# Last layer's folded Fourier branch: regrouped PSUM accumulation in the channel and token transforms

A Trainium2 kernel in Tile, reviewed for correctness before it was run.

## The reference

~~~python
import math
import jax, jax.numpy as jnp
from jax import lax
import numpy as np
D_MODEL = 2048
BATCH = 1
SEQ = 256
DEPTH = 2
N_HEADS = 8
N_KV_HEADS = 2
HEAD_DIM = 128
GQA_GROUP = N_HEADS // N_KV_HEADS
ATTN_WIDTH = N_HEADS * HEAD_DIM
KV_WIDTH = N_KV_HEADS * HEAD_DIM
Q_BLOCK = 128
ROPE_THETA = 10000.0
ROPE_PAIRS = HEAD_DIM // 4
N_FOURIER_GROUPS = 8
FOURIER_GROUP_CH = 128
FOURIER_WIDTH = N_FOURIER_GROUPS * FOURIER_GROUP_CH
OFF_Q = 0
OFF_K = OFF_Q + ATTN_WIDTH
OFF_V = OFF_K + KV_WIDTH
OFF_F = OFF_V + KV_WIDTH
OFF_GA = OFF_F + FOURIER_WIDTH
OFF_GF = OFF_GA + D_MODEL
IN_WIDTH = OFF_GF + D_MODEL
D_FF = 5632
CONV_W = 3
N_META = 16
GRID_W = 64
NORM_EPS = 1e-6
kernel_name = "hybrid_gqa_fourier_convffn_encoder"
def _rmsnorm(x, g):
    xf = x.astype(jnp.float32)
    y = xf * lax.rsqrt(jnp.mean(xf * xf, axis=-1, keepdims=True) + NORM_EPS)
    return (y * g.astype(jnp.float32)).astype(x.dtype)
def _rope_half(x, cos, sin):
    x1, x2 = jnp.split(x, 2, axis=-1)
    c = cos[:, None, :]
    s = sin[:, None, :]
    return jnp.concatenate([x1 * c - x2 * s, x1 * s + x2 * c], axis=-1)
def _rope_2d(x, cos_r, sin_r, cos_c, sin_c):
    half = HEAD_DIM // 2
    return jnp.concatenate([_rope_half(x[..., :half], cos_r, sin_r),
                            _rope_half(x[..., half:], cos_c, sin_c)], axis=-1)
def _attend_block(qb, k, v):
    scale = 1.0 / math.sqrt(HEAD_DIM)
    s = jnp.einsum('bqkgd,bskd->bkgqs', qb, k, preferred_element_type=jnp.float32) * scale
    p = jax.nn.softmax(s, axis=-1).astype(v.dtype)
    return jnp.einsum('bkgqs,bskd->bqkgd', p, v)
def _dwconv3_centred(u, w, b):
    up = jnp.pad(u, ((0, 0), (1, 1), (0, 0)))
    return up[:, :-2] * w[0] + up[:, 1:-1] * w[1] + up[:, 2:] * w[2] + b
def setup_inputs(seed: int = 0) -> dict:
    key = jax.random.key(seed)
    ks = jax.random.split(key, 16)
    f32 = jnp.float32
    n = lambda k, shape, fan_in: jax.random.normal(k, shape, f32) * (fan_in ** -0.5)
    return {
        "x": jax.random.normal(ks[0], (BATCH, SEQ, D_MODEL), f32),
        "meta_tokens": jax.random.normal(ks[1], (N_META, D_MODEL), f32),
        "norm_mix": 1.0 + 0.05 * jax.random.normal(ks[2], (DEPTH, D_MODEL), f32),
        "norm_ffn": 1.0 + 0.05 * jax.random.normal(ks[3], (DEPTH, D_MODEL), f32),
        "w_in": n(ks[4], (DEPTH, D_MODEL, IN_WIDTH), D_MODEL),
        "b_gate": 0.02 * jax.random.normal(ks[5], (DEPTH, 2 * D_MODEL), f32),
        "q_norm": 1.0 + 0.05 * jax.random.normal(ks[6], (DEPTH, HEAD_DIM), f32),
        "k_norm": 1.0 + 0.05 * jax.random.normal(ks[7], (DEPTH, HEAD_DIM), f32),
        "w_attn_br": n(ks[8], (DEPTH, ATTN_WIDTH, D_MODEL), ATTN_WIDTH),
        "w_four": n(ks[9], (DEPTH, FOURIER_WIDTH, D_MODEL), FOURIER_WIDTH),
        "w_out": n(ks[10], (DEPTH, D_MODEL, D_MODEL), D_MODEL),
        "w_up": n(ks[11], (DEPTH, D_MODEL, 2 * D_FF), D_MODEL),
        "w_conv": n(ks[12], (DEPTH, CONV_W, D_FF), CONV_W),
        "b_conv": 0.02 * jax.random.normal(ks[13], (DEPTH, D_FF), f32),
        "w_down": n(ks[14], (DEPTH, D_FF, D_MODEL), D_FF),
    }
def reference(x, meta_tokens, norm_mix, norm_ffn, w_in, b_gate, q_norm, k_norm,
              w_attn_br, w_four, w_out, w_up, w_conv, b_conv, w_down):
    B, n_tok, D = x.shape
    ROWS = n_tok // GRID_W
    L = n_tok + N_META
    n_blocks = n_tok // Q_BLOCK
    f32 = jnp.float32
    rows = jnp.repeat(jnp.arange(ROWS, dtype=f32), GRID_W)
    cols = jnp.tile(jnp.arange(GRID_W, dtype=f32), ROWS)
    zeros_meta = jnp.zeros((N_META,), f32)
    pos_r = jnp.concatenate([zeros_meta, rows])
    pos_c = jnp.concatenate([zeros_meta, cols])
    inv_freq = 1.0 / (ROPE_THETA ** (jnp.arange(ROPE_PAIRS, dtype=f32) / ROPE_PAIRS))
    ang_r = pos_r[:, None] * inv_freq[None, :]
    ang_c = pos_c[:, None] * inv_freq[None, :]
    cos_r, sin_r = jnp.cos(ang_r).astype(x.dtype), jnp.sin(ang_r).astype(x.dtype)
    cos_c, sin_c = jnp.cos(ang_c).astype(x.dtype), jnp.sin(ang_c).astype(x.dtype)
    meta = jnp.broadcast_to(meta_tokens.astype(x.dtype)[None], (B, N_META, D))
    h_stream = jnp.concatenate([meta, x], axis=1)
    for i in range(DEPTH):
        h = _rmsnorm(h_stream, norm_mix[i])
        proj = h @ w_in[i]
        q = proj[..., OFF_Q:OFF_K].reshape(B, L, N_HEADS, HEAD_DIM)
        k = proj[..., OFF_K:OFF_V].reshape(B, L, N_KV_HEADS, HEAD_DIM)
        v = proj[..., OFF_V:OFF_F].reshape(B, L, N_KV_HEADS, HEAD_DIM)
        f = proj[..., OFF_F:OFF_GA]
        gates = proj[..., OFF_GA:] + b_gate[i]
        g_attn = jax.nn.sigmoid(gates[..., :D])
        g_four = jax.nn.sigmoid(gates[..., D:])
        q = _rope_2d(_rmsnorm(q, q_norm[i]), cos_r, sin_r, cos_c, sin_c)
        k = _rope_2d(_rmsnorm(k, k_norm[i]), cos_r, sin_r, cos_c, sin_c)
        q = q.reshape(B, L, N_KV_HEADS, GQA_GROUP, HEAD_DIM)
        o_meta = _attend_block(q[:, :N_META], k, v).reshape(B, N_META, ATTN_WIDTH)
        q_blocks = q[:, N_META:].reshape(B, n_blocks, Q_BLOCK, N_KV_HEADS, GQA_GROUP, HEAD_DIM)
        q_blocks = jnp.moveaxis(q_blocks, 1, 0)
        o_real = lax.map(lambda qb: _attend_block(qb, k, v), q_blocks)
        o_real = jnp.moveaxis(o_real, 0, 1).reshape(B, n_tok, ATTN_WIDTH)
        attn = jnp.concatenate([o_meta, o_real], axis=1)
        a_br = attn @ w_attn_br[i]
        fg = f.reshape(B, L, N_FOURIER_GROUPS, FOURIER_GROUP_CH).astype(jnp.float32)
        fr = jnp.fft.fft2(fg, axes=(1, 3), norm="ortho").real.astype(x.dtype)
        s_br = fr.reshape(B, L, FOURIER_WIDTH) @ w_four[i]
        merged = g_attn * a_br + g_four * s_br
        h_stream = h_stream + merged @ w_out[i]
        h2 = _rmsnorm(h_stream, norm_ffn[i])
        up = h2 @ w_up[i]
        u_gate = _dwconv3_centred(up[..., :D_FF], w_conv[i], b_conv[i])
        u_val = up[..., D_FF:]
        h_stream = h_stream + (jax.nn.silu(u_gate) * u_val) @ w_down[i]
    return h_stream[:, N_META:]
_drawn_inputs = setup_inputs
def setup_inputs(seed=0):
    import zlib
    import numpy as np
    out = dict(_drawn_inputs(seed))
    spreads = {}
    factors = {'b_gate': 8.0, 'q_norm': 8.0, 'k_norm': 8.0, 'b_conv': 4.121}
    for name, (base, spread) in spreads.items():
        noise = np.random.default_rng([zlib.crc32(name.encode()), seed]).standard_normal(out[name].shape)
        drawn = base * np.exp(spread * noise) if base else spread * noise
        out[name] = __import__('jax').numpy.asarray(drawn.astype(out[name].dtype))
    for name, factor in factors.items():
        out[name] = (out[name] * factor).astype(out[name].dtype)
    return out
~~~

## The kernel before

This version passed the check below.

Parts that the change does not touch are left out, as marked.

~~~python
import math
from contextlib import ExitStack
import numpy as np
import concourse.bass as bass
import concourse.tile as tile
from concourse import mybir
from concourse._compat import with_exitstack
F32 = mybir.dt.float32
F32R = mybir.dt.float32r
AF = mybir.ActivationFunctionType
ALU = mybir.AluOpType
AX = mybir.AxisListType
P = 128
D = 2048
NM = 16
SEQ = 256
T = NM + SEQ
DEPTH = 2
KT = D // P
HD = 128
NH = 8
NKV = 2
NG = 8
DFF = 5632
FT = DFF // P
EPS = 1e-6
ROPE_THETA = 10000.0
GRID_W = 64
CW = 4
MG = 2
FF_SPLIT = (24, 20)
SETS = (12, 8)
NQ = sum(SETS)
KS = 2 * NQ
# ... lines 35 to 37 left out
NV = KT // 2
VSETS = ([8, 9, 10, 11, 4, 5, 6, 7], [14, 18, 15, 19, 12, 16, 13, 17])
VPAIRS = {i: (s, c) for s, v in enumerate(VSETS) for c, i in enumerate(v)}
FIRSTS = [sum(SETS[:i]) for i in range(len(SETS))]
PRODUCTS = [v for s in range(len(VSETS)) for v in _seven(s, 0, NV)] + [v for i, n in enumerate(SETS) for v in _seven(len(VSETS) + i, FIRSTS[i], n)]
UP_ORDER = [0, 1, 2, 3] + [i for v in VSETS for i in v[4:] + v[:4]] + list(range(NQ, FT // MG))
HOME = {}
# ... lines 45 to 47 left out
BEGIN = {(s, 0) for s in range(len(VSETS))} | {(i + len(VSETS), q) for i, q in enumerate(FIRSTS)}
END = {(s, NV - 1) for s in range(len(VSETS))} | {(i + len(VSETS), q + n - 1) for i, (q, n) in enumerate(zip(FIRSTS, SETS))}
DUE = ((0, 0), (7, 0), (43, 96), (62, 112), (64, 112), (98, 196), (100, 196), (118, 252), (120, 252))
TAIL_ORDER = (2, 3, 0, 1)
F0 = 1536
CS = T
LOW = 60
X_PAD, X_AT = 192, (11, 61)
G_AT, G_PAD = 59, 128
M_AT, M_PAD = ((43, 39), (21, 17)), (60, 22)
Q_AT, Q_PAD = (((59,), (63,)), ((61, 45), (57, 57))), (((76,), (84,)), ((62, 46), (62, 62)))
A_PAD, O_AT, D_AT = 48, 16, 15
def _branch(text):
    return tuple((t[:-1], int(t[-1])) for t in text.split())
BRANCH_ORDER = (
# ... lines 63 to 65 left out
BRANCH = ("ga", "gf", "s", "a", "o")
HC = 64
HC1 = HC + 1
PRE = (4, 7, 10, 13)
TH = T // 2 + 2
BLK = ((0, 16), (16, 144), (144, 272))
C_COS, C_SIN, C_MASK = 0, T, 2 * T
C_ID = 3 * T
C_CC = C_ID + P
C_SC = C_CC + HC1
C_BR = C_SC + HC1
C_GM = C_BR + 2 * TH
C_N = C_GM + NG
P_NM = 0
P_NF = P_NM + DEPTH * KT
P_BG = P_NF + DEPTH * KT
P_QN = P_BG + DEPTH * 2 * KT
P_KN = P_QN + DEPTH
P_CW = P_KN + DEPTH
P_CB = P_CW + DEPTH * 3 * FT
P_N = P_CB + DEPTH * FT
def _constants():
# ... lines 88 to 102 left out
    ang = 2.0 * np.pi * ((j[:, None] * j[None, :]) % P) / P
    cc = (np.cos(ang) / math.sqrt(P))[:, :HC1]
    sc = (np.sin(ang) / math.sqrt(P))[:, :HC1]
    sc[:, 0] = sc[:, HC] = 0.0
    n = np.arange(T)
    angl = 2.0 * np.pi * ((n[:, None] * n[None, :]) % T) / T
# ... lines 109 to 115 left out
    br = np.tile(br.reshape(NM, 2 * TH), (NG, 1))
    gm = (np.arange(P)[:, None] // NM == np.arange(NG)[None, :]).astype(np.float64)
    consts = np.concatenate([cos, sin, mask, eye, cc, sc, br, gm], 1).astype(f32)
    bmat = np.concatenate([b0, b1], 1).astype(f32)
    return np.ascontiguousarray(consts), np.ascontiguousarray(bmat)
def _consts_fold():
    j, c = np.arange(HC), np.arange(HC1)
    cc = np.cos(2.0 * np.pi * ((j[:, None] * c[None, :]) % P) / P) / math.sqrt(P)
    sc = np.sin(2.0 * np.pi * ((j[:, None] * c[None, :]) % P) / P) / math.sqrt(P)
    sc[:, 0] = sc[:, HC] = 0.0
    sc[0] = 0.0
    two = lambda m: np.kron(np.eye(2), m)
    sg = np.zeros((P, CW, 2, HC1))
    sa = np.zeros((P, 2, HC1))
    gq = np.zeros((P, CW))
    gm = (np.arange(P)[:, None] // 32 == np.arange(CW)[None, :]).astype(np.float64)
    for r in range(2 * NG):
        g, m = r % NG // 2, r % 2
        sg[r, g, m] = sa[r, m] = (-1.0) ** c / math.sqrt(P)
        gq[r, g] = 1.0
    a = np.concatenate([two(cc), two(sc), sa.reshape(P, -1), gq, gm], 1)
    return np.ascontiguousarray(a.astype(np.float32)), np.ascontiguousarray(sg.reshape(P, -1)[:2 * NG].astype(np.float32))
def _rep(ap, n):
    return ap.unsqueeze(1).to_broadcast([ap.shape[0], n, ap.shape[1]])
@with_exitstack
def encoder_kernel(ctx, tc, xT, params, consts, bmat, cfold, csign, w_fl, w_f64c, w_in, w_abr, w_four, w_f64, w_out, w_up, w_down, w_vn, w_dn, w_dt, out):
    nc = tc.nc
    per = ctx.enter_context(tc.tile_pool(name="per", bufs=1))
    wp = ctx.enter_context(tc.tile_pool(name="wp", bufs=3))
    psum = ctx.enter_context(tc.tile_pool(name="psum", bufs=4, space=bass.MemoryType.PSUM))
    dram = ctx.enter_context(tc.tile_pool(name="dram", bufs=1, space=bass.MemoryType.DRAM))
    fw = dram.tile([2 * KT, P, CW, MG * P], F32, name="fw")
    fwl = dram.tile([len(PRE), P, CW, MG * P], F32R, name="fwl")
    ft = dram.tile([4, NQ, P, CW, MG * P], F32, name="ft")
    fv = [dram.tile([4, NV, P, CW, MG * P], F32, name=f"fv{i}") for i in range(len(VSETS))]
    IN_F, IN_K, IN_V, IN_Q, IN_GA, IN_GF = 6, 4, 5, 0, 10, 18
    order = []
    for l in range(DEPTH):
        def g(w, mg, k0, k1):
            return [(w[l, mg, c], CW) for c in range(k0 // CW, k1 // CW)]
        if l == 0:
            f01 = [g(w_in, IN_F + i, 0, KT) for i in range(2)]
            order.append(((l, "f01"), [ch for pr in zip(*f01) for ch in pr]))
            for i in range(2, 4):
                order.append(((l, "f", i), g(w_in, IN_F + i, 0, KT)))
# ... lines 161 to 221 left out
    RAW, LOOK = 4, 2
# ... lines 223 to 226 left out
    def load_raw(i):
        src, n = chunks[i]
        assert i not in summed or summed[i] in ready_sums
        if i in small_w:
            assert "r64" not in st
            st["r64"] = st["pool"].tile([64, MG * P], F32, tag="r64", name="r64", bufs=1)
            nc.sync.dma_start(st["r64"], w_f64[small_w[i]])
        more = extra(i)
        if more and (i - first_mix) % (2 + 3 // more) == 1 + 3 // more:
            r = st["pool"].tile([P, CW, MG * P], F32, tag="raw5", name=f"raw{i}", bufs=more)
        else:
            r = wp.tile([P, CW, MG * P], F32, tag="raw", name=f"raw{i}", bufs=RAW)
# ... lines 239 to 258 left out
    def fold_w(i):
        r = st["pool"].tile([P, CW, MG * P], F32, tag="wpm", name=f"wpm{i}", bufs=1)
# ... lines 261 to 267 left out
    def split_w(i, a, b, parts="hl"):
        if i not in splits:
            splits[i] = tuple(lows[i] if t == "wl" and i in lows else
                              weight_rows(wp.tile([P, CW * CS], F32R, tag=t, name=f"{t}{i}"), i in streamed) for t in ("wh", "wl"))
# ... lines 272 to 315 left out
    def group(key, rhs, width, tag="mm"):
# ... lines 317 to 320 left out
        ps = [psum.tile([P, 512], F32, tag=tag, name=f"ps_{nm}_{m}") for m in range(MG)]
        nk = CW * len(chs)
        for j in range(len(chs)):
# ... lines 324 to 329 left out
            for n, (c, m) in enumerate(cm):
                kt = CW * j + c
                x = rhs(kt)
                sl = slice(m * P, (m + 1) * P)
                o = ps[m][:, :width]
                a, b = x
# ... lines 336 to 342 left out
    def split_w64(l, i):
        r = st.pop("r64")
        w = st["pool"].tile([96, MG * P], F32R, tag="w64", name="w64", bufs=2)
# ... lines 346 to 348 left out
    def four_group(key, fr, x64, w64, evac):
# ... lines 350 to 357 left out
        for m in range(MG):
            sl = slice(m * P, (m + 1) * P)
            ps = [psum.tile([P, 512], F32, tag="mm", name=f"ps_s{m}{e}") for e in range(2)]
            for j in range(2):
# ... lines 362 to 375 left out
    def first_groups(pss):
        assert order[st["grp"]][0] == (0, "f01")
        st["grp"] += 1
        ps = [psum.tile([P, 512], F32, tag="mm", name=f"ps_f01_{m}") for m in range(2 * MG)]
        pss += [ps[:MG], ps[MG:]]
        for kt in range(KT // CW * 2 * CW):
# ... lines 382 to 395 left out
            for m in range(MG):
                sl = slice(m * P, (m + 1) * P)
                o = ps[MG * j + m][:, :T]
                a, b = xH[:, k, :], xL[:, k, :]
# ... lines 400 to 411 left out
    XT = per.tile([P, KT, T], F32, name="XT")
    xf = per.tile([P, KT * 2 * T + X_PAD], F32R, name="xHL")
    xHLs = [xf[:, o:o + 2 * (KT * T + LOW)].rearrange("p (r x) -> p r x", r=2)[:, :, :KT * T].rearrange("p r (k t) -> p r k t", k=KT) for o in X_AT]
    xHL, xH, xL = xHLs[0], xHLs[0][:, 0], xHLs[0][:, 1]
    prm = per.tile([P, P_N], F32, name="prm")
    cst = per.tile([P, C_N], F32, name="cst")
    ones = per.tile([P, P], F32R, name="ones")
    warm = per.tile([P, 1], F32, name="warm")
    mhalf = per.tile([P, 24], F32, name="mhalf")
    BP = 2 * TH + 4
    BB = per.tile([P, 2 * BP], F32R, name="BB").rearrange("p (r x) -> p r x", r=2)[:, :, :2 * TH].rearrange("p r (b n) -> p r b n", b=2)
    BH, BL = BB[:, 0], BB[:, 1]
    bgh = per.tile([P, DEPTH * 2 * KT], F32, name="bgh")
    br3 = per.tile([P, 2, TH], F32R, name="br3")
    rstdB = per.tile([P, T], F32, name="rstdB")
    acc = per.tile([P, T], F32, name="acc")
    V3 = per.tile([P, NKV, P], F32R, name="V3")
    remE = per.tile([P, NG, NM], F32, name="remE")
    remO = per.tile([P, NG, NM], F32, name="remO")
    o64 = per.tile([P, 2, P], F32R, name="o64")
    o64m = per.tile([P, P], F32, name="o64m")
    small = ctx.enter_context(tc.tile_pool(name="small", bufs=4))
    nc.gpsimd.dma_start(remE[:, 0, 0:1], chunks[1][0][:, 0, 0:1])
    nc.gpsimd.memset(mhalf, -0.5)
    nc.scalar.dma_start(prm[:, 0:P_BG], params[:, 0:P_BG])
    nc.scalar.activation(warm, mhalf[:, 0:1], AF.Copy)
    r0 = wp.tile([P, CW, MG * P], F32, tag="raw", name="raw0", bufs=RAW)
# ... lines 439 to 442 left out
    raws[1] = wp.tile([P, CW, MG * P], F32, tag="raw", name="raw1", bufs=RAW)
# ... lines 444 to 453 left out
    nc.gpsimd.memset(o64m, 0.0)
    nc.gpsimd.memset(remE, 0.0)
    nc.gpsimd.memset(remO, 0.0)
    cos = cst[:, C_COS:C_COS + T]
    sin = cst[:, C_SIN:C_SIN + T]
    mask = cst[:, C_MASK:C_MASK + T]
    ident = cst[:, C_ID:C_ID + P]
    ccm = cst[:, C_CC:C_CC + HC1]
    scm = cst[:, C_SC:C_SC + HC1]
    brem = cst[:, C_BR:C_BR + 2 * TH].rearrange("p (e n) -> p e n", e=2)
    gmask = cst[:, C_GM:C_GM + NG]
    def bc2(ap):
        return _rep(ap, 2)
# ... lines 467 to 475 left out
    def norm_sum(m):
        sq = small.tile([P, T], F32, tag="sq", name="sq", bufs=2)
# ... lines 478 to 485 left out
    def prepare(pool):
        tt = lambda *v, **kw: tc.keep_in_program_order(nc.vector.tensor_tensor(*v, **kw))
        dma = lambda *v: tc.keep_in_program_order(nc.gpsimd.dma_start(*v))
        tile_ = lambda n: pool.tile([P, CW, MG * P], F32, tag="ws", name=n, bufs=10)
        folds = [(w_fl[k], k) for k in range(KT)] + [(w_four[1, j, c], KT + 2 * j + c) for j in range(NG) for c in range(2)]
        sums = []
        for s_, f, wd, nq in ((0, fv[0], w_vn[0], NV), (len(VSETS), ft, w_dn, NQ)):
            for k in range(nq):
                sums += [(wd[h, nq * e + k], (s_, f, q, k)) for h, e, q in ((0, 0, 0), (1, 0, 2), (1, 1, 1), (0, 1, 3))]
        def fold(held, n, j):
# ... lines 496 to 502 left out
            if j in PRE:
                h = pool.tile([P, CW, MG * P], F32R, tag="ws", name=f"wh{n}", bufs=10)
# ... lines 505 to 529 left out
    def weight_sums():
        rows = lambda ap: ap.rearrange("k p c m -> (k p) (c m)")
        def issue(out_, s, **kw):
            tick = small.tile([P, 1], F32, tag="tick", name="tick", bufs=1)
# ... lines 534 to 551 left out
    def halves(v, tag):
        hi = small.tile(list(v.shape), F32R, tag=tag, name=tag + "h")
        nc.vector.tensor_copy(hi, v)
        low = small.tile(list(v.shape), F32, tag=tag, name=tag + "l")
# ... lines 556 to 560 left out
    def norm_stats(holder, gap=0):
        am = small.tile([P, P // NM, NM], F32, tag="am", name="am", bufs=1)
# ... lines 563 to 566 left out
        ps = psum.tile([P, 512], F32, tag="aux", name="ps_nst")
        for i in range(3):
            nc.tensor.transpose(ps[:, i * P:(i + 1) * P], lhs[i], ident)
        ms = small.tile([P, 3], F32, tag="ms", name="ms")
        nc.vector.tensor_reduce(ms, ps[:, 0:3 * P].rearrange("p (i n) -> p i n", i=3), axis=AX.X, op=ALU.add)
        nc.vector.tensor_scalar(ms, ms, 1.0 / D, EPS, op0=ALU.mult, op1=ALU.add)
        tok = small.tile([P, 3], F32, tag="tok", name="tok")
# ... lines 574 to 578 left out
        for v in parts:
            dg = small.tile([P, T], F32R, tag="sq", name="dg", bufs=2)
# ... lines 581 to 584 left out
        pb = psum.tile([P, 512], F32, tag="aux", name="ps_nb")
        spread(pb[:, :T], dgs)
        nc.scalar.copy(rstdB, pb[:, :T])
        tok2 = small.tile([P, 3], F32, tag="tok2", name="tok2")
# ... lines 589 to 592 left out
    BEFORE = 2
# ... lines 594 to 600 left out
    for l in range(DEPTH):
# ... lines 602 to 607 left out
        with tc.tile_pool(name=f"mix{l}", bufs=1) as mp:
            E = mp.tile([P, 4, 2, TH] if last else [P, NG, T], F32, tag="q1b" if last else "q1", name="E")
            e64 = mp.tile([2 * NG, TH], F32, tag="u", name="e64", bufs=2) if last else None
# ... lines 611 to 613 left out
            def o1_tiles():
                for n, t in ((AHn, "aH"), (ALn, "aL")):
                    t_ = mp.tile([P, n], F32R, tag=t, name="o1" + t)
                    o1.append(t_[:, :4 * 4 * HC].rearrange("p (i b c) -> p i b c", i=4, b=4))
            if not last:
                o1_tiles()
            o1r = mp.tile([P, 4, P], F32R, tag="om", name="o1r")
            if last:
                two = mp.tile([P, 2, CW, MG * P], F32R, tag="fr", name="low2")
                for n_, (i, e) in enumerate(early.items()):
                    lows[i] = two[:, n_] if n_ < 2 else mp.tile([P, CW, MG * P], F32R, tag="raw5", name=f"low{i}", bufs=2)
            else:
                fr = mp.tile([P, 4, 2, 2, TH], F32R, tag="fr", name="fr")
            x64 = mp.tile([96, TH], F32R, name="x64")
            def rt(name):
                return mp.tile([P, 2, 2 * TH], F32, tag="r", name=name, bufs=7)[:, :, :T]
            def rw(name):
                return mp.tile([P, 2, 2 * TH], F32, tag="r", name=name, bufs=7)
            def ut(name):
                return mp.tile([P, T], F32R, tag="u", name=name, bufs=2)
            def f_evac(i, ps):
                ft = rt("ft")
                for m in range(MG):
                    nc.vector.tensor_tensor(ft[:, m, :], ps[m][:, :T], rstdB, op=ALU.mult)
                g2 = slice(2 * i, 2 * i + 2)
                tt = nc.vector.tensor_tensor
                nc.vector.tensor_copy(E[:, g2, 0:1], ft[:, :, 0:1])
                tt(E[:, g2, 1:128], ft[:, :, 1:128], ft[:, :, 271:144:-1], op=ALU.add)
                tt(E[:, g2, 128:256], ft[:, :, 1:129], ft[:, :, 271:143:-1], op=ALU.subtract)
                tt(remE[:, g2, 0:8], ft[:, :, 128:136], ft[:, :, 144:136:-1], op=ALU.add)
                nc.vector.tensor_copy(remE[:, g2, 8:9], ft[:, :, 136:137])
                tt(remO[:, g2, 9:16], ft[:, :, 129:136], ft[:, :, 143:136:-1], op=ALU.subtract)
                push(f_chan(i), 11 if l == 0 and i == 1 else 8)
            def chan_out(i, pv):
                hh = o1[0][:, i]
                nc.scalar.copy(hh, pv[:, :, 0:HC])
                nc.vector.tensor_tensor(o1[1][:, i], pv[:, :, 0:HC], hh.bitcast(F32), op=ALU.subtract)
                for m in range(2):
                    h1 = o64[:, 0, 4 * m + i:4 * m + i + 1]
                    nc.scalar.copy(h1, pv[:, m, HC:HC1])
                    nc.vector.tensor_tensor(o64[:, 1, 4 * m + i:4 * m + i + 1], pv[:, m, HC:HC1], h1.bitcast(F32), op=ALU.subtract)
            def f_chan(i):
                pa = psum.tile([P, 512], F32, tag="aux", name="ps_fa")
                pv = pa[:, 0:4 * HC1].rearrange("p (b n) -> p b n", b=4)
                for m in range(2):
                    gi = 2 * i + m
                    nc.tensor.matmul(pv[:, m, :], E[:, gi, 0:128], ccm, start=True, stop=True)
                    nc.tensor.matmul(pv[:, 2 + m, :], E[:, gi, 128:256], scm, start=True, stop=True)
                chan_out(i, pv)
                if i == 3:
                    hold["fold"] = True
                    yield 1
                    pr = psum.tile([P, 512], F32, tag="aux", name="ps_fr")
                    nc.tensor.matmul(pr[:, :HC1], remE.rearrange("p g n -> p (g n)"), ccm, start=True, stop=False)
                    nc.tensor.matmul(pr[:, :HC1], remO.rearrange("p g n -> p (g n)"), scm, start=False, stop=True)
                    for m in range(2):
                        nc.vector.tensor_scalar(o64m[:, 4 * m:4 * m + 4], gmask[:, m:NG:2], pr[:, HC:HC1], None, op0=ALU.mult)
                    nc.gpsimd.memset(o1r[96:P].bitcast(F32), 0.0)
                    for q in range(4):
                        rows = slice(32 * q, 32 * q + 32)
                        bd = small.tile([32, 2, HC], F32, tag="bd", name="bd", bufs=2)
                        for m in range(2):
                            nc.scalar.activation(bd[:, m, :], pr[rows, :HC], AF.Copy, scale=gmask[rows, 2 * q + m:2 * q + m + 1])
                        bf = bd.rearrange("p m c -> p (m c)")
                        nc.scalar.copy(o1r[0:32, q, :], bf)
                        nc.vector.tensor_copy(o1r[64:96, q, :], o1r[0:32, q, :].bitcast(F32))
                        nc.vector.tensor_tensor(o1r[32:64, q, :], bf, o1r[0:32, q, :].bitcast(F32), op=ALU.subtract)
                    yield 5
                    yield from f_tok()
                    hold["ftok"] = True
                yield 1
            def f_tok():
                pb = psum.tile([P, 512], F32, tag="aux", name="ps_f64")
# ... lines 687 to 695 left out
                for i in range(0 if last else 4):
                    fs = rw("fs")[:, :, :TH]
                    for b in range(2):
                        pb = psum.tile([P, 512], F32, tag="aux", name="ps_fb")
                        oh, ol = (t_[:, i, 2 * b:2 * b + 2, :].rearrange("p m c -> p (m c)") for t_ in o1)
                        nc.tensor.matmul(pb[:, :2 * TH].rearrange("p (r n) -> p r n", r=2), oh, BB[:, :, b, :], start=True, stop=False)
                        nc.tensor.matmul(pb[:, :TH], ol, BH[:, b, :], start=False, stop=False)
                        nc.tensor.matmul(pb[:, :TH], o1r[:, i, :], br3[:, b, :], start=False, stop=True)
                        nc.scalar.copy(fs[:, b], pb[:, TH:2 * TH])
                        nc.vector.tensor_tensor(fs[:, b], pb[:, :TH], fs[:, b], op=ALU.add)
# ... lines 706 to 708 left out
                for i in range(4 if last else 0):
                    pb = psum.tile([P, 512], F32, tag="aux", name="ps_fb")
                    pv = pb.rearrange("p (e n) -> p e n", e=2)[:, :, :TH]
                    for b in range(2):
                        oh, ol = (t_[:, i, 2 * b:2 * b + 2, :].rearrange("p m c -> p (m c)") for t_ in o1)
                        nc.tensor.matmul(pv[:, b, :], oh, BH[:, b, :], start=True, stop=False)
                        nc.tensor.matmul(pv[:, b, :], oh, BL[:, b, :], start=False, stop=False)
                        nc.tensor.matmul(pv[:, b, :], ol, BH[:, b, :], start=False, stop=False)
                        nc.tensor.matmul(pv[:, b, :], o1r[:, i, :], br3[:, b, :], start=False, stop=True)
                    nc.scalar.copy(fr[:, i, :, 0, :], pv)
                    nc.vector.tensor_tensor(fr[:, i, :, 1, :], pv, fr[:, i, :, 0, :].bitcast(F32), op=ALU.subtract)
                    yield 2
            if l == 0:
# ... lines 722 to 744 left out
                tc.keep_in_program_order(nc.vector.tensor_tensor(BL, bt, BH.bitcast(F32), op=ALU.subtract))
                nc.gpsimd.memset(br3[96:P].bitcast(F32), 0.0)
                for a in (0, 32):
                    nc.scalar.copy(br3[a:a + 32], brem[a:a + 32])
                tc.keep_in_program_order(nc.vector.tensor_tensor(br3[64:96], brem[32:64], br3[32:64].bitcast(F32), op=ALU.subtract))
                tc.keep_in_program_order(nc.vector.tensor_scalar(bgh, prm[:, P_BG:P_BG + DEPTH * 2 * KT], 0.5, None, op0=ALU.mult))
                f_evac(3, group((l, "f", 3), xr(0), T))
            else:
                push(norm_stats(hold), 8)
                nc.gpsimd.memset(remE, 0.0)
                nc.gpsimd.memset(remO, 0.0)
                w64c = rw("w64c").rearrange("p a b -> p (a b)")[:, :KT * NG].rearrange("p (k r) -> p k r", k=KT)
                nc.sync.dma_start(w64c, w_f64c)
                w64s = mp.tile([P, 2, 2 * TH], F32R, tag="r", name="w64s", bufs=7)
                w64s = w64s.rearrange("p a b -> p (a b)")[:, :KT * 2 * NG].rearrange("p (k r) -> p k r", k=KT)
                nc.scalar.copy(w64s[:, :, 0:NG], w64c)
                nc.vector.tensor_tensor(w64s[:, :, NG:], w64c, w64s[:, :, 0:NG].bitcast(F32), op=ALU.subtract)
            NS, NA = 8, 5
            def fold_setup():
                hA = mp.tile([P, AHn], F32R, tag="aH", name="hA")
                hB = mp.tile([P, ALn], F32R, tag="aL", name="hB")
# ... lines 766 to 796 left out
            def folded_f(slots, E):
# ... lines 798 to 800 left out
                for g in (0, 1, 2, 3):
                    ps[g] = [psum.tile([P, 512], F32, tag="aux" if g < 2 else "mm", name=f"ps_f{g}{e}") for e in range(2)]
                p64 = ps[0][0][:2 * NG, 2 * TH:3 * TH]
                hf = None
                wx = {}
                for k in range(KT):
# ... lines 807 to 832 left out
                    for q, g in kg:
                        h, lo_, sl = wx[q]
                        for e in range(2):
                            w = slice(e * P, (e + 1) * P)
                            o2 = ps[g][e][:, :2 * TH].rearrange("p (r n) -> p r n", r=2)
                            nc.tensor.matmul(o2, h[:, g, w], sl[:, e], start=q == 0, stop=False)
# ... lines 839 to 842 left out
                        if k == KT - 1:
# ... lines 844 to 849 left out
                            if g == 0:
                                nc.scalar.copy(e64, p64)
            def folded_chan(E):
                cf = rw("cf").rearrange("p a b -> p (a b)")
                nc.sync.dma_start(cf[:, :cfold.shape[1]], cfold)
                sg = rw("sg").rearrange("p a b -> p (a b)")[:2 * NG, :CW * 2 * HC1]
                nc.sync.dma_start(sg, csign)
                n2 = 2 * HC1
                cct, sct, sat = (cf[:, a * n2:(a + 1) * n2] for a in range(3))
                gq, gm = cf[:2 * NG, 3 * n2:3 * n2 + CW], cf[:, 3 * n2 + CW:3 * n2 + 2 * CW]
                e64r = small.tile([2 * NG, CW, 2 * NM], F32, tag="am", name="e64r", bufs=1)
                yield 4
                for i in range(4):
                    pa = psum.tile([P, 512], F32, tag="aux", name="ps_fa")
                    nc.tensor.matmul(pa[:, 0:n2], E[:, i, 0, 0:P], cct, start=True, stop=False)
                    nc.tensor.matmul(pa[:, 0:n2], e64[:, 0:P], sg[:, i * n2:(i + 1) * n2], start=False, stop=True)
                    nc.tensor.matmul(pa[:, n2:2 * n2], E[:, i, 1, 0:P], sct, start=True, stop=True)
                    chan_out(i, pa[:, 0:4 * HC1].rearrange("p (b n) -> p b n", b=4))
                    yield 2
                rE, rO = (t_.rearrange("p g n -> p (g n)").rearrange("p (g n) -> p g n", g=4) for t_ in (remE, remO))
                nc.vector.tensor_copy(rE[:, :, 0:9], E[:, :, 0, P:P + 9])
                nc.vector.tensor_copy(rO[:, :, 9:16], E[:, :, 1, P:P + 7])
                nc.vector.memset(e64r, 0.0)
                nc.vector.tensor_tensor(e64r[:, :, 0:9], _rep(e64[:, P:P + 9], CW), gq.unsqueeze(2).to_broadcast([2 * NG, CW, 9]), op=ALU.mult)
                yield 1
                pr = psum.tile([P, 512], F32, tag="aux", name="ps_fr")
                nc.tensor.matmul(pr[:, :n2], remE.rearrange("p g n -> p (g n)"), cct, start=True, stop=False)
                nc.tensor.matmul(pr[:, :n2], e64r.rearrange("p g n -> p (g n)"), sat[:2 * NG], start=False, stop=False)
                nc.tensor.matmul(pr[:, :n2], remO.rearrange("p g n -> p (g n)"), sct, start=False, stop=True)
                hold["fold"] = True
                prv = pr[:, :n2].rearrange("p (m c) -> p m c", m=2)
                for m in range(2):
                    nc.vector.tensor_scalar(o64m[:, 4 * m:4 * m + 4], gm, prv[:, m, HC:HC1], None, op0=ALU.mult)
                nc.gpsimd.memset(o1r[96:P].bitcast(F32), 0.0)
                for q in range(4):
                    rows = slice(32 * q, 32 * q + 32)
                    a, b, c = (o1r[32 * j:32 * j + 32, q, :].rearrange("p (m c) -> p m c", m=2) for j in range(3))
                    nc.scalar.copy(a, prv[rows, :, :HC])
                    nc.vector.tensor_copy(c, a.bitcast(F32))
                    nc.vector.tensor_tensor(b, prv[rows, :, :HC], a.bitcast(F32), op=ALU.subtract)
                yield 5
                yield from f_tok()
# ... lines 892 to 903 left out
            def sums_t(dst, blocks):
                n = len(blocks)
                ss = psum.tile([P, 512], F32, tag="aux", name="ps_ss")
# ... lines 907 to 923 left out
            kH = mp.tile([P, NKV, T], F32R, name="kH")
            kL = mp.tile([P, NKV, T], F32R, name="kL")
            VH = mp.tile([P, NKV, 2, P], F32R, name="VH")
            VL = mp.tile([P, NKV, 2, P], F32R, name="VL")
# ... lines 928 to 932 left out
            for m in range(MG):
                km = small.tile([P, P // NM, NM], F32, tag="sqm", name="sqm", bufs=2)
                nc.vector.tensor_copy(km, _rep(ksq[:, m, 0:NM], P // NM))
                kms.append(km.rearrange("p a b -> p (a b)"))
            def kstats():
                kss = small.tile([P, 2, 3], F32, tag="kss", name="kss")
# ... lines 939 to 942 left out
                rk = small.tile([P, 2, 3], F32, tag="rk", name="rk")
# ... lines 944 to 946 left out
                for kv in range(NKV):
                    dks = [ut("dk"), small.tile([P, T], F32R, tag="sq", name="dk", bufs=2)]
# ... lines 949 to 952 left out
                    pk = psum.tile([P, 512], F32, tag="aux", name="ps_kb")
# ... lines 954 to 969 left out
            vt = mp.tile([P, NKV, 3 * P], F32, tag="q2b" if last else "q2", name="vt")
# ... lines 971 to 974 left out
            def vtrans():
                for kv in range(NKV):
                    pv = psum.tile([P, 512], F32, tag="aux", name="ps_vt")
                    for b in range(3):
                        s0 = (b + 1) % 3 * P
                        nc.tensor.transpose(pv[:, b * P:(b + 1) * P], vt[:, kv, s0:s0 + P], ident)
                    pb = pv[:, 0:2 * P].rearrange("p (b n) -> p b n", b=2)
                    nc.scalar.copy(VH[:, kv], pb)
                    nc.vector.tensor_tensor(VL[:, kv], pb, VH[:, kv].bitcast(F32), op=ALU.subtract)
                    rem = pv[:, 2 * P:3 * P]
                    nc.scalar.copy(V3[0:16, kv, :], rem[0:16])
                    nc.scalar.copy(V3[32:48, kv, :], rem[32:48])
# ... lines 987 to 992 left out
            pns = [mp.tile([P, 3 * P], F32, name=f"pn{i}") for i in range(3)]
# ... lines 994 to 996 left out
            def q_stage(i, qp, qsq, qs=None):
                kv, j = i // 2, i % 2
                sl = slice(2 * j, 2 * j + 2)
                if j == 0:
                    qvs.append(small.tile([P, 9], F32, tag="qv", name="qv"))
                    qsms.append(small.tile([P, 2, 4, NM], F32, tag="sqm", name="sqm", bufs=2))
# ... lines 1003 to 1011 left out
                if j:
# ... lines 1013 to 1016 left out
                    rq = small.tile([P, 9], F32, tag="rq", name="rq")
# ... lines 1018 to 1036 left out
            def attention(kv, rq):
                qm = mp.tile([P, 2, 2, 4, NM], F32R, tag="qm", name="qm")
# ... lines 1039 to 1042 left out
                PHf = mp.tile([P, AHn], F32R, tag="aH", name="PH")
                PLf = mp.tile([P, ALn], F32R, tag="aL", name="PL")
                PH = PHf.rearrange("p (h b t) -> p b h t", b=3, h=4)
                PL = PLf[:, :2 * 4 * T].rearrange("p (h b t) -> p b h t", b=2, h=4)
                def scores(item):
# ... lines 1048 to 1054 left out
                    ss = psum.tile([P, 512], F32, tag="aux", name="ps_s")
# ... lines 1056 to 1058 left out
                    mx = small.tile([P, 1], F32, tag="mx", name="mx")
                    nc.vector.tensor_reduce(mx, ss[:, :T], axis=AX.X, op=ALU.max)
                    nb = small.tile([P, 1], F32, tag="nb", name="nb")
                    nc.vector.tensor_scalar(nb, mx, rcol, -1.0, op0=ALU.mult, op1=ALU.mult)
                    pe = mp.tile([P, T], F32, tag="pe", name="pe", bufs=2)
                    sm = small.tile([P, 1], F32, tag="sm", name="sm")
                    nc.scalar.activation(pe, ss[:, :T], AF.Exp, bias=nb, scale=rcol, accum_out=sm)
                    return pe, sm
                def normalise(pe, sm):
                    rs = small.tile([P, 1], F32, tag="rs", name="rs")
# ... lines 1069 to 1075 left out
                def transposed(item, pn):
                    pt = psum.tile([P, 512], F32, tag="aux", name="ps_pt")
# ... lines 1078 to 1096 left out
                def values(h):
                    po = psum.tile([P, 512], F32, tag="aux", name="ps_pv")
# ... lines 1099 to 1139 left out
            for i in range(4):
# ... lines 1141 to 1143 left out
                if last:
                    if i in (0, 2):
                        until(hold, "vt" if i == 0 else "fold")
                        for t_, n in ((qH, "q1"), (qL, "q2")):
                            o = Q_AT[l][t_ is qL][i // 2]
                            t = mp.tile([P, 4 * T + Q_PAD[l][t_ is qL][i // 2]], F32R, tag=n + "ab"[i // 2], name=n)
                            t_.append(t[:, o:o + 4 * T].rearrange("p (h t) -> p h t", t=T))
                elif i == 0:
                    until(hold, "vt")
                    until(hold, "fold")
                    for t_, n in ((qH, "q1"), (qL, "q2")):
                        o = Q_AT[l][t_ is qL][0]
                        t = mp.tile([P, NH * T + Q_PAD[l][t_ is qL][0]], F32R, tag=n, name=n)[:, o:o + NH * T].rearrange("p (h t) -> p h t", t=T)
                        t_ += [t[:, 0:4], t[:, 4:8]]
                if last and i == 1:
# ... lines 1159 to 1165 left out
                    fr = mp.tile([P, 4, 2, 2, TH], F32R, tag="fr", name="fr")
# ... lines 1167 to 1180 left out
            for half in range(2):
                mH = mL = None
                for n_, (kind, i) in enumerate(BRANCH_ORDER[half]):
# ... lines 1184 to 1191 left out
                    elif kind == "s":
                        def s_evac(m, ps, th=thf[i]):
                            e, o = (mp.tile([P, TH], F32, tag=t, name=t) for t in ("se", "so"))
# ... lines 1195 to 1197 left out
                            sp = mp.tile([P, T], F32, tag="sp", name="sp", bufs=2)
# ... lines 1199 to 1203 left out
                    else:
                        if mH is None:
                            drain()
                            mHf = mp.tile([P, AHn], F32R, tag="aH", name="mH")
                            mLf = mp.tile([P, ALn], F32R, tag="aL", name="mL")
# ... lines 1209 to 1225 left out
        with tc.tile_pool(name=f"ffn{l}", bufs=1) as fp:
# ... lines 1227 to 1232 left out
            def gate(i):
# ... lines 1234 to 1236 left out
                for m in range(MG):
                    u = fp.tile([P, T], F32, tag="u", name="u", bufs=3)
# ... lines 1239 to 1243 left out
            def conv(i, us):
                for m in range(MG):
# ... lines 1246 to 1249 left out
                    cv = fp.tile([P, T], F32, tag="cv", name="cv", bufs=4)
# ... lines 1251 to 1262 left out
            for c, n in enumerate(() if last else FF_SPLIT):
                gf = fp.tile([P, FF_SPLIT[0] * 2 * T + G_PAD], F32R, tag="gHL", name="gHL")
# ... lines 1265 to 1280 left out
            if last:
                X0, X1 = 26, 32
                XF = XT.rearrange("p k t -> p (k t)")
                asum = XF[:, 0:NQ * P].rearrange("p (k t) -> p k t", k=NQ)
                own = fp.tile([P, (KS - (X1 - X0)) * SEQ + A_PAD], F32, name="act")
# ... lines 1286 to 1288 left out
                vR = [[[flat(own[:, a + 4 * c:a + 4 * c + 4]) for c in range(2)] for a in (SETS[0], NQ + SETS[0] - (X1 - X0))],
                      [[flat(fp.tile([P, 4, SEQ], F32, tag=f"late{h}{c}", name="vR")) for c in range(2)] for h in range(2)]]
                vs = fp.tile([P, NV, P], F32, name="vs")
                res = fp.tile([P, 2, D], F32, name="res")
                NT = FT - KS
                tails = []
                tk1, tk2 = slice(0, P), slice(P, SEQ)
                def act(k, n, tk):
                    assert k + n <= X0 or k >= X1 or X0 <= k and k + n <= X1
# ... lines 1298 to 1300 left out
                def to_tokens():
                    for b in range(4):
                        for h in range(2):
                            pt = psum.tile([P, 512], F32, tag="aux", name="ps_rt")
# ... lines 1305 to 1317 left out
                sgn = small.tile([P, 2, 2], F32, tag="sgn", name="sgn", bufs=1)
                def add(h, b, ps, minus=0, cols=(0, 512)):
# ... lines 1320 to 1324 left out
                    if left[h, b] == (c1 < 512):
                        nc.scalar.dma_start(out[P * h:P * h + P, n0:n0 + c1 - c0], r)
                xt = [slice(NM + P * h, NM + P * h + P) for h in range(2)]
                plain = {0: (0, 0), 1: (NV, 0), 3: (NV, 1)}
                made = {}
# ... lines 1330 to 1346 left out
                def split_unit(s_, p, k, n, v):
                    t_ = fp.tile([P, 6 * P + 64], F32R, tag="opnd", name="opnd", bufs=2)
# ... lines 1349 to 1379 left out
                def products():
# ... lines 1381 to 1383 left out
                    bank.extend([psum.tile([P, 512], F32, tag="aux", name=f"ps_p{i}{h}") for h in range(2)] for i in range(2))
# ... lines 1385 to 1434 left out
                def gate_values(i, us):
# ... lines 1436 to 1439 left out
                    pt = psum.tile([P, 512], F32, tag="mm", name="ps_vr")
# ... lines 1441 to 1447 left out
                    for m in range(MG):
                        nc.vector.tensor_tensor(act(HOME[2 * i + m], 1, slice(0, SEQ))[:, 0], cs[m][:, lo2:T], pt[:, SEQ * m:SEQ * m + SEQ], op=ALU.mult)
                    yield 2
                    home(i)
                    hold["value", i] = True
                pending = []
                for i in UP_ORDER:
# ... lines 1455 to 1468 left out
                    for m in range(MG):
# ... lines 1470 to 1472 left out
                        if j < KS:
                            nc.vector.tensor_tensor(act(HOME[j], 1, slice(0, SEQ))[:, 0], cv, v, op=ALU.mult)
                        else:
                            nc.vector.tensor_tensor(cv, cv, v, op=ALU.mult)
                            if not tails:
                                tails += [fp.tile([P, NT, SEQ], F32R, tag=f"late0{c}", name=f"t{c}") for c in range(2)]
                            split_to(tails[0][:, j - KS], tails[1][:, j - KS], cv)
                    home(i)
                for b in TAIL_ORDER:
# ... lines 1482 to 1486 left out
                    ps = [psum.tile([P, 512], F32, tag="mm", name=f"ps_t{r}") if r < 2 else bank[(len(SETS) + len(VSETS)) % 2][0] for r in range(len(regs))]
# ... lines 1488 to 1512 left out
def _four(w):
    d = w.shape[0]
    wz = np.concatenate([w, np.zeros((d, 1, D), w.dtype)], 1)
    c = np.arange(HC)
    pair = lambda q: [np.concatenate([P * g + c for g in (2 * q, 2 * q + 1)]),
                      np.concatenate([np.where(c == 0, NG * P, P * g + P - c) for g in (2 * q, 2 * q + 1)])]
    rows = np.concatenate([pair(2 * h + q)[k] for h in range(2) for k in range(2) for q in range(2)])
    w64 = np.zeros((d, 64, D), w.dtype)
# ... lines 1521 to 1533 left out
def kernel(**inputs):
# ... lines 1535 to 1559 left out
    args = [nc.dram_tensor(f"in_{n}", v.shape, mybir.dt.from_np(v.dtype), kind="ExternalInput").ap()
            for n, v in arrays.items()]
    args.append(nc.dram_tensor("out", (SEQ, D), F32, kind="ExternalOutput").ap())
# ... lines 1563 to 1567 left out
~~~

## The change

The change trims TensorE work in the last layer's Fourier path. The folded channel matrices `cct` and `sct` are block-diagonal, so `twice` multiplies only the two non-zero 64-row blocks, each into its own 65 columns. The small `e64` product now opens the bank, so the blocks can accumulate after it. In the token transform, the remainder product for both parities `b` becomes one matmul over `pv` with the whole of `br3`, in place of one per parity.

~~~diff
--- before.py
+++ after.py
@@ -713,9 +713,9 @@
                         oh, ol = (t_[:, i, 2 * b:2 * b + 2, :].rearrange("p m c -> p (m c)") for t_ in o1)
                         nc.tensor.matmul(pv[:, b, :], oh, BH[:, b, :], start=True, stop=False)
                         nc.tensor.matmul(pv[:, b, :], oh, BL[:, b, :], start=False, stop=False)
                         nc.tensor.matmul(pv[:, b, :], ol, BH[:, b, :], start=False, stop=False)
-                        nc.tensor.matmul(pv[:, b, :], o1r[:, i, :], br3[:, b, :], start=False, stop=True)
+                    nc.tensor.matmul(pv, o1r[:, i, :], br3, start=False, stop=True)
                     nc.scalar.copy(fr[:, i, :, 0, :], pv)
                     nc.vector.tensor_tensor(fr[:, i, :, 1, :], pv, fr[:, i, :, 0, :].bitcast(F32), op=ALU.subtract)
                     yield 2
             if l == 0:
@@ -857,14 +857,18 @@
                 n2 = 2 * HC1
                 cct, sct, sat = (cf[:, a * n2:(a + 1) * n2] for a in range(3))
                 gq, gm = cf[:2 * NG, 3 * n2:3 * n2 + CW], cf[:, 3 * n2 + CW:3 * n2 + 2 * CW]
                 e64r = small.tile([2 * NG, CW, 2 * NM], F32, tag="am", name="e64r", bufs=1)
+                def twice(o, x, c, stop):
+                    for m in range(2):
+                        r, k = slice(HC * m, HC * m + HC), slice(HC1 * m, HC1 * m + HC1)
+                        nc.tensor.matmul(o[:, k], x[r], c[r, k], start=False, stop=stop, skip_group_check=True)
                 yield 4
                 for i in range(4):
                     pa = psum.tile([P, 512], F32, tag="aux", name="ps_fa")
-                    nc.tensor.matmul(pa[:, 0:n2], E[:, i, 0, 0:P], cct, start=True, stop=False)
-                    nc.tensor.matmul(pa[:, 0:n2], e64[:, 0:P], sg[:, i * n2:(i + 1) * n2], start=False, stop=True)
-                    nc.tensor.matmul(pa[:, n2:2 * n2], E[:, i, 1, 0:P], sct, start=True, stop=True)
+                    nc.tensor.matmul(pa[:, 0:n2], e64[:, 0:P], sg[:, i * n2:(i + 1) * n2], start=True, stop=True)
+                    twice(pa[:, 0:n2], E[:, i, 0, 0:P], cct, False)
+                    twice(pa[:, n2:2 * n2], E[:, i, 1, 0:P], sct, True)
                     chan_out(i, pa[:, 0:4 * HC1].rearrange("p (b n) -> p b n", b=4))
                     yield 2
                 rE, rO = (t_.rearrange("p g n -> p (g n)").rearrange("p (g n) -> p g n", g=4) for t_ in (remE, remO))
                 nc.vector.tensor_copy(rE[:, :, 0:9], E[:, :, 0, P:P + 9])
@@ -872,11 +876,11 @@
                 nc.vector.memset(e64r, 0.0)
                 nc.vector.tensor_tensor(e64r[:, :, 0:9], _rep(e64[:, P:P + 9], CW), gq.unsqueeze(2).to_broadcast([2 * NG, CW, 9]), op=ALU.mult)
                 yield 1
                 pr = psum.tile([P, 512], F32, tag="aux", name="ps_fr")
-                nc.tensor.matmul(pr[:, :n2], remE.rearrange("p g n -> p (g n)"), cct, start=True, stop=False)
-                nc.tensor.matmul(pr[:, :n2], e64r.rearrange("p g n -> p (g n)"), sat[:2 * NG], start=False, stop=False)
-                nc.tensor.matmul(pr[:, :n2], remO.rearrange("p g n -> p (g n)"), sct, start=False, stop=True)
+                nc.tensor.matmul(pr[:, :n2], e64r.rearrange("p g n -> p (g n)"), sat[:2 * NG], start=True, stop=True)
+                twice(pr[:, :n2], remE.rearrange("p g n -> p (g n)"), cct, False)
+                twice(pr[:, :n2], remO.rearrange("p g n -> p (g n)"), sct, True)
                 hold["fold"] = True
                 prv = pr[:, :n2].rearrange("p (m c) -> p m c", m=2)
                 for m in range(2):
                     nc.vector.tensor_scalar(o64m[:, 4 * m:4 * m + 4], gm, prv[:, m, HC:HC1], None, op0=ALU.mult)
~~~

## The check

The check is the build for the chip, then a run in the instruction-level simulator with its race detector on. The run must end, and the outputs must be finite and agree with the reference within bounds. The ways it can end:

A. it passes
B. a data race: two accesses to the same memory (SBUF, PSUM or DRAM) that nothing orders, a PSUM bank conflict among them
C. a semaphore race: a wait that different increments can meet, or an increment or clear that is not ordered with a wait and can change what the wait sees
D. deadlock or hang: instructions wait on each other for ever, whether the build finds the cycle, the simulator stops, or the run times out
E. NaN or inf turns up in an output or on the way
F. wrong values: finite, but they differ from the reference by more than the check allows
G. a read of memory that was never written or still holds another tile's data, or an access out of bounds
H. the build refuses the kernel: no space, an operand or instruction that the hardware rules do not allow, or a check of the builder such as low-precision accumulation
I. the chip stops the program with an error

## The review, before the run

**Token transform, `f_tok` with `last`.** This place deserves the least trust.

`pb` is one `[P, 512]` fp32 tile, which is one 2 KiB bank. `pv` is its `[P, 2, TH]` view with TH = 272/2 + 2 = 138. Parity 0 holds columns 0..137 and parity 1 holds columns 256..393, so both lie in the same bank and in all four quadrants.

The Trainium skill, "PSUM — Partial Sum Buffer", says that a matmul with the first flag clears the written bits of the whole bank over the quadrants it writes, not only of its own columns. A later matmul without the flag then overwrites wherever the bit is clear.

Bit states for one `i`, before the change:
- The four `b=0` matmuls, including `o1r` × `br3[:, 0]`, all finish before `b=1` issues `start=True`.
- That clear costs nothing, because parity 0 receives no further write.

Bit states for one `i`, after the change:
1. `b=0`: `oh·BH` with `start=True`, then `oh·BL` and `ol·BH`. Columns 0..137 hold the main sum and their bits are set.
2. `b=1`: `matmul(pv[:, b, :], oh, BH[:, b, :], start=True, stop=False)` clears the bank. Columns 0..137 keep their data, but their bits are now clear. Columns 256..393 are written and set, and two more products accumulate there.
3. `nc.tensor.matmul(pv, o1r[:, i, :], br3, start=False, stop=True)` adds on columns 256..393. On columns 0..137 it **overwrites**.

Parity 0 therefore keeps only the remainder term and loses the whole main product. This happens on all four trips of `i`.

`nc.scalar.copy(fr[:, i, :, 0, :], pv)` and the subtract then carry it into `fr`, `w_four`, the gate merge and `w_out`. Every number is finite, and half of the Fourier branch in layer 1 is wrong by its main term. No tolerance covers that.

Semaphores do not help, because the matmuls already run in program order. Running `b=1` first would only lose the other parity.

A simulator check on accumulation groups could object earlier. `b=1` starts a group while `b=0`'s group is open in the bank, and these lines do not pass `skip_group_check`.

**Channel transform, `folded_chan`.**
- `e64` × `sg` has `start=True` and writes M = 128, so it clears the bank in all quadrants and sets columns 0..129.
- `twice` on `cct` then adds on 0..64 and 65..129.
- `twice` on `sct` targets 130..259. Their bits are clear, so each half overwrites once. This is sound only because the clear covers the bank, which is the rule that breaks `f_tok`.
- `pr`: `e64r` opens columns 0..129, and `remE` and `remO` add to them. Sound.
- Blocks: `two(cc)` is `kron(eye(2), cc)` with `cc` of 64×65. Slices `r` (64 rows) and `k` (65 columns) pick exactly the non-zero blocks, and the dropped terms are zeros.

**Row tiles.** The two halves of `twice` have K = 64 at partitions 0 and 64, and both write the same bank. The skill's PSUM page says that different row tiles must not write one bank at the same time. This is a hazard on silicon, and possibly a reported bank conflict, but the simulator may well run TensorE in order.

**Checked and found safe.**
- Shapes: `pv` and `br3` are both `[P, 2, 138]`, so N = 276 ≤ 512.
- `br3` and `o1r` are filled before use, and rows 96..127 are zeroed.
- No tile, tag or slot count changes. `pa`, `pr` and `pb` still take one `aux` slot each.
- Readers of `pa`, `pr` and `pv` follow the last matmul through Tile's dependencies.
- Every column read was written, so no NaN arises.

Chances: A 4%, B 6%, C 1%, D 1%, E 1%, F 71%, G 3%, H 11%, I 2%.

Forecast: F

## The result

The version failed with a data race.

~~~text
PsumBankConflict: PSUM bank conflict (core 0): PE WRITE(ps_fa_17484) and the earlier PE WRITE(ps_fa_17484) both use PSUM bank 4, partitions 0-31, and nothing orders them: the earlier instruction is PE instruction #11239 and engine PE is only synchronized with PE instructions through #11206. PSUM collision: two Tensor Engine matmuls from different row tiles (stationary operands at SBUF partitions 0 and 64, tiling mode 64x128) write the same PSUM bank quadrant (partitions 0-127 and 0-127) without ordering. The PE array runs different row tiles of one tiling mode concurrently; on trn2 this is NRT error 1004 (PSUM_COLLISION) at 4 or more fp32 columns per matmul and silently wrong sums at 1-2 columns. Order the two with a semaphore wait, or put them on different banks. (neuron-cc's scheduler fences such pairs, in a pass concourse does not run; Tile serializes the accesses to each PSUM bank.)
Prior Instruction I-17486 :  PE Matmult wait:S[DMAHW4_49]>=1056 out=[dt.float32@ps_fa_17484_set:[[512, 128], [1, 65]]] in=[dt.float32@cf_17449_set:[[552, 64], [1, 65]], dt.float32@E_16270_set:[[1104, 64], [1, 128]]] start_tensor_calc=False stop_tensor_calc=False tile_size=(64, 128) tile_position=(0, 0) 
Current Instruction I-17487 :  PE Matmult out=[dt.float32@ps_fa_17484_set+65:[[512, 128], [1, 65]]] in=[dt.float32@cf_17449_set+35393:[[552, 64], [1, 65]], dt.float32@E_16270_set+70656:[[1104, 64], [1, 128]]] start_tensor_calc=False stop_tensor_calc=False tile_size=(64, 128) tile_position=(64, 0) 
~~~

## The repair

A later version passed the same check. Against the failing version:

~~~diff
--- before.py
+++ after.py
@@ -703,24 +703,24 @@
                         nc.tensor.matmul(pb[:, :TH], o1r[:, i, :], br3[:, b, :], start=False, stop=True)
                         nc.scalar.copy(fs[:, b], pb[:, TH:2 * TH])
                         nc.vector.tensor_tensor(fs[:, b], pb[:, :TH], fs[:, b], op=ALU.add)
                     nc.scalar.copy(fr[:, i, :, 0, :], fs)
                     nc.vector.tensor_tensor(fr[:, i, :, 1, :], fs, fr[:, i, :, 0, :].bitcast(F32), op=ALU.subtract)
                     yield 4
                 for i in range(4 if last else 0):
                     pb = psum.tile([P, 512], F32, tag="aux", name="ps_fb")
                     pv = pb.rearrange("p (e n) -> p e n", e=2)[:, :, :TH]
+                    nc.tensor.matmul(pv, o1r[:, i, :], br3, start=True, stop=True)
                     for b in range(2):
                         oh, ol = (t_[:, i, 2 * b:2 * b + 2, :].rearrange("p m c -> p (m c)") for t_ in o1)
-                        nc.tensor.matmul(pv[:, b, :], oh, BH[:, b, :], start=True, stop=False)
-                        nc.tensor.matmul(pv[:, b, :], oh, BL[:, b, :], start=False, stop=False)
-                        nc.tensor.matmul(pv[:, b, :], ol, BH[:, b, :], start=False, stop=False)
-                    nc.tensor.matmul(pv, o1r[:, i, :], br3, start=False, stop=True)
+                        nc.tensor.matmul(pv[:, b, :], oh, BH[:, b, :], start=False, stop=False, skip_group_check=True)
+                        nc.tensor.matmul(pv[:, b, :], oh, BL[:, b, :], start=False, stop=False, skip_group_check=True)
+                        nc.tensor.matmul(pv[:, b, :], ol, BH[:, b, :], start=False, stop=True, skip_group_check=True)
                     nc.scalar.copy(fr[:, i, :, 0, :], pv)
                     nc.vector.tensor_tensor(fr[:, i, :, 1, :], pv, fr[:, i, :, 0, :].bitcast(F32), op=ALU.subtract)
                     yield 2
             if l == 0:
                 def sums(pss):
                     for m in range(KT):
                         norm_sum(m)
                         yield 4 if m % 4 == 3 else 1
                     yield from norm_stats(hold, 4)
@@ -852,40 +852,50 @@
             def folded_chan(E):
                 cf = rw("cf").rearrange("p a b -> p (a b)")
                 nc.sync.dma_start(cf[:, :cfold.shape[1]], cfold)
                 sg = rw("sg").rearrange("p a b -> p (a b)")[:2 * NG, :CW * 2 * HC1]
                 nc.sync.dma_start(sg, csign)
                 n2 = 2 * HC1
                 cct, sct, sat = (cf[:, a * n2:(a + 1) * n2] for a in range(3))
                 gq, gm = cf[:2 * NG, 3 * n2:3 * n2 + CW], cf[:, 3 * n2 + CW:3 * n2 + 2 * CW]
                 e64r = small.tile([2 * NG, CW, 2 * NM], F32, tag="am", name="e64r", bufs=1)
-                def twice(o, x, c, stop):
+                yield 4
+                sg4 = sg.rearrange("p (i m c) -> p i m c", i=CW, m=2)
+                for i in range(0, 4, 2):
+                    pas = [psum.tile([P, 512], F32, tag="aux", name="ps_fa")[:, 0:4 * HC1].rearrange("p (i e c) -> p i e c", i=2, e=2) for m in range(2)]
                     for m in range(2):
-                        r, k = slice(HC * m, HC * m + HC), slice(HC1 * m, HC1 * m + HC1)
-                        nc.tensor.matmul(o[:, k], x[r], c[r, k], start=False, stop=stop, skip_group_check=True)
-                yield 4
-                for i in range(4):
-                    pa = psum.tile([P, 512], F32, tag="aux", name="ps_fa")
-                    nc.tensor.matmul(pa[:, 0:n2], e64[:, 0:P], sg[:, i * n2:(i + 1) * n2], start=True, stop=True)
-                    twice(pa[:, 0:n2], E[:, i, 0, 0:P], cct, False)
-                    twice(pa[:, n2:2 * n2], E[:, i, 1, 0:P], sct, True)
-                    chan_out(i, pa[:, 0:4 * HC1].rearrange("p (b n) -> p b n", b=4))
-                    yield 2
+                        nc.tensor.matmul(pas[m][:, :, 0, :], e64[:, 0:P], sg4[:, i:i + 2, m, :], start=True, stop=True)
+                    for q in range(2):
+                        for e, c in enumerate((cct, sct)):
+                            for m in range(2):
+                                r = slice(HC * m, HC * m + HC)
+                                nc.tensor.matmul(pas[m][:, q, e, :], E[r, i + q, e, 0:P], c[r, HC1 * m:HC1 * m + HC1], start=False, stop=True,
+                                                 skip_group_check=True)
+                    for m in range(2):
+                        x = pas[m]
+                        hh, ll = (t_[:, i:i + 2, m::2, :] for t_ in o1)
+                        nc.scalar.copy(hh, x[:, :, :, 0:HC])
+                        nc.vector.tensor_tensor(ll, x[:, :, :, 0:HC], hh.bitcast(F32), op=ALU.subtract)
+                        h1, l1 = (o64[:, r, 4 * m + i:4 * m + i + 2] for r in range(2))
+                        x1 = x[:, :, 0, HC:HC1].rearrange("p i c -> p (i c)")
+                        nc.scalar.copy(h1, x1)
+                        nc.vector.tensor_tensor(l1, x1, h1.bitcast(F32), op=ALU.subtract)
+                    yield 4
                 rE, rO = (t_.rearrange("p g n -> p (g n)").rearrange("p (g n) -> p g n", g=4) for t_ in (remE, remO))
                 nc.vector.tensor_copy(rE[:, :, 0:9], E[:, :, 0, P:P + 9])
                 nc.vector.tensor_copy(rO[:, :, 9:16], E[:, :, 1, P:P + 7])
                 nc.vector.memset(e64r, 0.0)
                 nc.vector.tensor_tensor(e64r[:, :, 0:9], _rep(e64[:, P:P + 9], CW), gq.unsqueeze(2).to_broadcast([2 * NG, CW, 9]), op=ALU.mult)
                 yield 1
                 pr = psum.tile([P, 512], F32, tag="aux", name="ps_fr")
-                nc.tensor.matmul(pr[:, :n2], e64r.rearrange("p g n -> p (g n)"), sat[:2 * NG], start=True, stop=True)
-                twice(pr[:, :n2], remE.rearrange("p g n -> p (g n)"), cct, False)
-                twice(pr[:, :n2], remO.rearrange("p g n -> p (g n)"), sct, True)
+                nc.tensor.matmul(pr[:, :n2], remE.rearrange("p g n -> p (g n)"), cct, start=True, stop=False)
+                nc.tensor.matmul(pr[:, :n2], e64r.rearrange("p g n -> p (g n)"), sat[:2 * NG], start=False, stop=False)
+                nc.tensor.matmul(pr[:, :n2], remO.rearrange("p g n -> p (g n)"), sct, start=False, stop=True)
                 hold["fold"] = True
                 prv = pr[:, :n2].rearrange("p (m c) -> p m c", m=2)
                 for m in range(2):
                     nc.vector.tensor_scalar(o64m[:, 4 * m:4 * m + 4], gm, prv[:, m, HC:HC1], None, op0=ALU.mult)
                 nc.gpsimd.memset(o1r[96:P].bitcast(F32), 0.0)
                 for q in range(4):
                     rows = slice(32 * q, 32 * q + 32)
                     a, b, c = (o1r[32 * j:32 * j + 32, q, :].rearrange("p (m c) -> p m c", m=2) for j in range(3))
                     nc.scalar.copy(a, prv[rows, :, :HC])
~~~

## Which parts matter

Each of these was run through the same check:

- only the part of the repair at lines 712 to 717 (from `for b in range(2):`) of the failing version: failed with a data race, as before
- only the part of the repair at lines 880 to 882 (from `nc.tensor.matmul(pr[:, :n2], e64r.rearrange("p g n -> p (g n)"), sat[:`) of the failing version: failed with a data race, as before
- the repair without its part at lines 861 to 872 (from `def twice(o, x, c, stop):`) of the failing version: failed with a data race, as before

## Why

**The pair that collides.** The fault is in `twice`:

`nc.tensor.matmul(o[:, k], x[r], c[r, k], start=False, stop=stop, skip_group_check=True)`

With `r = slice(HC * m, HC * m + HC)` and HC = 64, trip `m=0` takes its operands from partitions 0..63 and trip `m=1` from 64..127. Each contracts over K = 64, so each becomes a row tile of the array: `tile_size=(64, 128)` at `tile_position=(0, 0)` and `(64, 0)`. Both write all 128 output partitions of one PSUM tile, 65 columns each.

The offsets in the message locate the pair:
- `E` is `[P, 4, 2, TH]`, a row of 4·2·138 = 1104. I-17486 reads it at offset 0. I-17487 reads it at 70656 = 64·1104, which is partition 64, column 0.
- The `cf` offset is 35393 = 64·552 + 65, which is row 64, column 65. That is the second diagonal block of `cct`.
- The outputs start at columns 0 and 65.

So this is the first call, `twice(pa[:, 0:n2], E[:, i, 0, 0:P], cct, False)`, at `i=0`, with `m=0` against `m=1`. The columns are disjoint, but the bank and the quadrants are the same.

**Why nothing orders them.** I-17487 carries no wait. PE is known to be synchronized with itself only through #11206, and the earlier write is #11239. The array runs different row tiles of one tiling mode concurrently, so issue order is not accepted as an order here. The earlier code used one K = 128 matmul with the block-diagonal matrix, which has no second row tile.

**What the repair does.** The part at lines 861 to 872 allocates two PSUM tiles, `pas`, and lets `m` choose between them. The `E` products from rows 0..63 go only to `pas[0]` and those from rows 64..127 only to `pas[1]`; an `e64` product with K = 16 opens each bank. This is the message's own remedy, "put them on different banks". It cures the conflict and does not hide it. The evacuation is rewritten to match: `m::2` picks `b = m` and `b = m + 2` in `o1`, and two values of `i` share a bank.

The part at lines 880 to 882 returns the `remE` and `remO` products of `pr` to full K = 128 matmuls and drops `twice`. It removes two more calls of the same pattern. It is also needed because the first part deletes `twice`.

The part at lines 712 to 717 has no bearing on this message. It makes the remainder matmul open the bank once for both parities, and the main products then accumulate.

**What the runs decide.** The `f_tok` part alone fails as before. The `pr` part alone fails as before. The repair without lines 861 to 872 fails as before. So that part is necessary, and neither of the other two removes the race by itself.

**What stays open.**
- Lines 861 to 872 and 880 to 882 without the `f_tok` part were not run.
- The review's claim that `f_tok` loses parity 0 follows from the whole-bank clear, and the repair's reordering fits it, but no run isolates it. The simulator stopped in `folded_chan`, which reaches `yield from f_tok()` only after its loop.
- Whether `twice` on `pr` would have been reported was not shown, since the run stopped earlier.
- The message says Tile serializes accesses to each PSUM bank, yet no wait was emitted here. The reason is not shown.

## On a chip

Yes, it would do harm. The Trainium skill, "PSUM — Partial Sum Buffer", reports a measured `PSUM_COLLISION` (status 1004) when two row tiles of one tiling mode write one bank and quadrant at four or more fp32 columns per matmul, and here each writes 65. The tool message says the same.

## The review in hindsight

The review found the cause and then set it aside: "This is a hazard on silicon, and possibly a reported bank conflict, but the simulator may well run TensorE in order." That assumed that executing in order prevents a report. A race detector asks what orders two accesses, and the review named no wait between the two halves of `twice`. It had already written that both halves have K = 64 at partitions 0 and 64 and write the same bank, and it had cited the rule against exactly that. B still received 6%.

The verdict on the channel transform looked at written bits ("This is sound only because the clear covers the bank") and at the block slices, and passed `pr` as "Sound" on the written bits. The row-tile paragraph that follows speaks of `twice` in general, but those verdicts were left unqualified.

Order was missed too. `folded_chan` issues `twice` in its loop and calls `yield from f_tok()` afterwards, and a comparison of outputs comes only when the run has ended. Even with the `f_tok` fault real, the row-tile conflict comes first.

The `f_tok` argument itself is consistent with the repair, but the runs neither confirm nor refute it.

## What to carry to other kernels

When a K = 128 matmul is split into blocks of one tiling mode at different start partitions, treat the blocks as row tiles that run concurrently. Check that no two of them write the same PSUM bank and quadrant, even at disjoint columns. Give such row tiles different banks, as the repair does for the two halves of `E`, or order them with a semaphore wait. Program order on TensorE did not count as an order between these two row tiles for the race check.
